# A change to a kernel

A Trainium2 kernel in raw Bass. Each change is traced through the code before it is run; then its result is given, and at the end why.

## The inputs

From the reference program:

~~~python
D_MODEL = 1024
BATCH = 1
SEQ = 256
DEPTH = 2
GRID_W = 64
CTX_LEN = 256
N_MIXERS = 4
N_MOD = 9
BLOCK_Q = 128
ROPE_BASE = 10000.0
EPS = 1e-6
NEG_INF = -1e30
D_FF = 2816
GQA_HEADS = 16
GQA_KV_HEADS = 4
GQA_HEAD_DIM = 64
GQA_WINDOW = 128
DIFF_HEADS = 8
DIFF_HEAD_DIM = 64
HGRN_HEADS = 8
HGRN_KEY_DIM = 128
HGRN_VAL_DIM = D_MODEL // HGRN_HEADS
HGRN_CHUNK = 64
MLA_HEADS = 16
MLA_Q_LORA = 256
MLA_KV_LORA = 256
MLA_NOPE = 64
MLA_ROPE = 32
MLA_V_DIM = 64
RET_HEADS = 4
RET_DK = 128
RET_DV = 128
RET_CHUNK = 128
RET_THETA = 10000.0
DIL_HEADS = 8
DIL_DH = 64
DIL_PATTERNS = ((128, 1), (512, 4), (2048, 16))
DIL_BLOCK = 128
ROPE_THETA = 500000.0
ROT_DIM = DIL_DH // 4
GLA_HEADS = 4
GLA_DK = (D_MODEL // 2) // GLA_HEADS
GLA_DV = D_MODEL // GLA_HEADS
GLA_LOWRANK = 16
GLA_TAU = 16.0
GLA_CHUNK = 64
FFN_HIDDEN = 2816
EVEN_IN = sum(EVEN_SIZES)
EVEN_MIX = RET_HEADS * RET_DV + DIL_HEADS * DIL_DH
GLA_IN = sum(GLA_SIZES)
GLA_MIX = GLA_HEADS * GLA_DV
def setup_inputs(seed=0):
    out = dict(first_inputs(seed))
    for name, value in second_inputs(seed + 1).items():
        if name != "x":
            out[name + "_2"] = value
    return out
def setup_inputs(seed=0):
    import zlib
    import numpy as np
    out = dict(_drawn_inputs(seed))
    spreads = {}
    factors = {'gqa_sinks': 8.0, 'diff_subln_w': 2.794, 'gla_b_a_2': 2.782}
    for name, (base, spread) in spreads.items():
        noise = np.random.default_rng([zlib.crc32(name.encode()), seed]).standard_normal(out[name].shape)
        drawn = base * np.exp(spread * noise) if base else spread * noise
        out[name] = jnp.asarray(drawn.astype(out[name].dtype))
    for name, factor in factors.items():
        out[name] = (out[name] * factor).astype(out[name].dtype)
    return out
~~~

## The kernel

This version passes the check below. Parts that the changes do not touch are left out, as marked.

~~~python
import math
from contextlib import ExitStack
import numpy as np
import concourse.bass as bass
from concourse import mybir
F32 = mybir.dt.float32
F32R = mybir.dt.float32r
U32 = mybir.dt.uint32
ACTF = mybir.ActivationFunctionType
ALU = mybir.AluOpType
AX = mybir.AxisListType
P = 128
S = 256
D = 1024
DT = D // P
FF = 2816
FT = FF // P
KH = FT // 2
DOWN_K = (8, 8, 6)
NMOD = 9
EPS = 1e-6
NEG = -1e30
H_GQA, KV_GQA, HD = 16, 4, 64
H_DIFF = 8
LAMBDA_INIT = 0.8 - 0.6 * math.exp(-0.3 * 1)
H_RET, H_DIL = 4, 8
H_GLA, GLA_DV, GLA_C, GLA_R = 4, 256, 64, 16
ADA_FIRST = 20
ADA_TILES = NMOD * DT
def rope_rotation(dim, half, period):
    r = np.zeros((P, P), np.float32)
    for base in range(0, P, period):
        for block in range(0, dim, 2 * half):
            for j in range(half):
                lo, hi = base + block + j, base + block + half + j
                r[hi, lo] = -1.0
                r[lo, hi] = 1.0
    return r
def rope_angles(kind):
    pos = np.arange(S, dtype=np.float32)
    if kind == "axial":
# ... lines 42 to 44 left out
        return np.tile(ang, (1, 2)).T
# ... lines 46 to 52 left out
    return np.tile(one, (1, 2)).T
def constants():
    c = {}
    i, j = np.arange(S)[:, None], np.arange(S)[None, :]
    for kind in ("axial", "ret", "dil"):
# ... lines 58 to 83 left out
    c["gla_mask"] = np.tile(inside, (1, 2)).astype(np.uint32)
    return {k: np.ascontiguousarray(v.astype(v.dtype if v.dtype == np.uint32 else np.float32)) for k, v in c.items()}
COLS = {"norm_w": 48, "final_norm_w": 8, "ada_b": 144, "pre2": 16, "mix2": 16, "post2": 16, "final2": 8,
        "subln": 1, "sinks": 16}
COL_AT = dict(zip(COLS, np.cumsum([0] + list(COLS.values()))[:-1].tolist()))
N_COLS = sum(COLS.values())
class Gemm:
    def __init__(self, kind, iters, k, t, src, rhs=None, ready=None, dst=None, gate=None, hid0=0, i0=0, ada=None):
        self.kind, self.iters, self.k, self.t, self.src, self.rhs, self.ready = kind, iters, k, t, src, rhs, ready
        self.dst, self.gate, self.hid0, self.i0 = dst, gate, hid0, i0
        self.ada = ada
        self.order = [("a" if kind == "ada" else "w", b) for b in range(4)]
        self.down = kind == "res" and k == FT
        if self.down:
            self.order = [("w", b) for b in range(12)]
        self.n = len(self.order)
        self.p0 = self.e0 = self.r0 = self.a0 = 0
        self.norm = None
        self.tiles = 4
    def depth(self, j):
        return DOWN_K[self.order[j][1] % 3] if self.down else DT
def build(nc, A):
    ctx = ExitStack()
    with ctx:
        def sem(name):
            return ctx.enter_context(nc.semaphore(name))
        def sb(name, shape, dt=F32, stack=ctx):
            return stack.enter_context(nc.sbuf_tensor(name, shape, dt))
        xT = sb("xT", [P, DT, 2 * S])
        XH = sb("XH", [P, DT, 2 * S], F32R)
        XL = sb("XL", [P, DT, 2 * S], F32R)
        raw = sb("raw", [P, 4, DT, P])
        WH = sb("WH", [P, 4, DT, P], F32R)
        WL = sb("WL", [P, 4, DT, P], F32R)
        mods = sb("mods", [P, 2 * ADA_TILES, 2])
        scaleA = sb("scaleA", [P, 2, 3, DT, 2])
        gates = sb("gates", [P, 2, 3, DT, 2])
        halves = sb("halves", [P, 2, DT])
        cols = sb("cols", [P, N_COLS])
        csil = sb("csil", [P, DT, 2])
        c_all = sb("c_all", [P, 2, D])
        a_rows = sb("a_rows", [P, 2, D])
        a_prod = sb("a_prod", [P, D], mybir.dt.bfloat16)
        a_acc = sb("a_acc", [P, 4, 2])
        c4 = sb("c4", [P, DT, 4], F32R)
        ones_d = sb("ones_d", [P, P])
        ones_e = sb("ones_e", [P, P])
        ones_1 = sb("ones_1", [P, P])
        ident = sb("ident", [P, P])
        sq = sb("sq", [P, 2, 2 * S])
        rstd = sb("rstd", [P, 2 * S])
        tn = sb("tn", [P, 2, 2 * S])
        sg = sb("sg", [P, 2, 2 * S])
        fold = sb("fold", [4, 2])
        sums = sq[0:4, 0, :]
        hf = tn
        eps = sb("eps", [P, 1])
        token = sb("token", [P, 16])
        root_seed = sb("root_seed", [P, 1])
        def arena(*specs):
            stack = ExitStack()
            got = [sb(n, s, d, stack) for n, s, d in specs]
            stack.close()
            return got
        HH, HL = arena(("HH", [P, FT, 2 * S], F32R), ("HL", [P, FT, 2 * S], F32R))
        att_tiles = lambda n: [(f"{n}_s", [P, 4, 512], F32), (f"{n}_p", [P, 2, 512], F32),
                               (f"{n}_pt", [P, 2, 512], F32), (f"{n}_small", [P, 64, 8], F32)]
        rope_t = lambda n: [(f"{n}_cos", [P, S], F32), (f"{n}_sin", [P, S], F32), (f"{n}_rot", [P, P], F32)]
        (g_proj, g_ks, g_vn, g_o, g_mask, g_maskr, g_identr, g_swap, g_rt, g_rc, g_nsink, g_cos, g_sin, g_rot, g_p, g_pt,
         g_max, g_nm, g_es, g_den) = arena(
            ("g_proj", [P, 12, 2 * S], F32), ("g_ks", [P, 2, 2 * S], F32), ("g_vn", [P, 4, KV_GQA, HD + 2], F32),
            ("g_o", [P, 4, 1024], F32), ("g_mask", [P, 2, P], F32), ("g_maskr", [P, 2, P], F32R), ("g_identr", [P, P], F32R),
            ("g_swap", [P, P], F32), ("g_rt", [P, 2, 2 * S], F32), ("g_rc", [P, 2, 2 * S], F32),
            ("g_nsink", [P, 16], F32), *rope_t("g"),
            ("g_p", [P, 2, 2, 512], F32), ("g_pt", [P, 2, 2, 512], F32), ("g_max", [P, 2, 4], F32),
# ... lines 159 to 177 left out
        psum = ctx.enter_context(nc.psum_tensor("bank", [P, 8, 512], F32))
        bank = [psum[:, i, :] for i in range(8)]
# ... lines 180 to 198 left out
        res_done = sem("res_done")
        hid_high = sem("hid_high")
        hid_low = sem("hid_low")
        sq_ready = sem("sq_ready")
        sq_sum = sem("sq_sum")
# ... lines 204 to 212 left out
        def rows(w):
            return w.rearrange("(k p) n -> p k n", p=P)
        gemms = []
        state = {"p0": 0, "e0": 0, "r0": 0, "norms": 0, "hid": 0, "split": 0, "a0": 0}
        steps = []
        def add(g):
            g.p0, g.e0, g.r0, g.a0 = state["p0"], state["e0"], state["r0"], state["a0"]
            state["p0"] += g.n * g.iters
            if g.kind == "res":
                state["r0"] += 4 * g.iters
            elif g.kind != "ada":
                state["e0"] += g.iters
            if g.ada is not None:
                state["a0"] += g.iters
            gemms.append(g)
            steps.append(("gemm", g))
            return g
        def wide(weights, slot):
            return weights[:, slot, 0:DT, :].rearrange("p (k c) n -> p k (c n)", k=2)
        def x_in(k, t):
            return XH[:, k, 0:t], XL[:, k, 0:t]
        def hid_in(k, t):
            return HH[:, k, 0:t], HL[:, k, 0:t]
        def norm(t, weight, shift=None, mode="split"):
            n = dict(i=state["norms"], t=t, weight=weight, shift=shift, mode=mode, h0=state["split"],
                     last=gemms[-1] if gemms[-1].kind == "res" and steps[-1][0] != "norm" else None)
            state["norms"] += 1
            state["split"] += DT if mode == "split" else 0
            if n["last"]:
                n["last"].norm = n
            steps.append(("norm", n))
            return n
        def ada_norm(l, n, t):
            return norm(t, lambda k, half: scaleA[:, l, n, k, half:half + 1],
                        lambda k, half: mods[:, l * ADA_TILES + 3 * n * DT + k, half:half + 1])
        def plain_norm(name, l, mode="split"):
            at = COL_AT[name] + DT * l
            return norm(S, lambda k, half: cols[:, at + k:at + k + 1], None, mode)
        def at(name, d):
            return A[name][bass.ds(d, 1), :, :, :].rearrange("o p k n -> (o p) k n")
        def ada_src(i, b, tile):
            return at(f"ada_w{b}", i + tile // 4)
        def ffn(n, t, gate, wg, wu, wd, ada=((KH, None),)):
            ready, hid0, i0 = (lambda k: (n_low, n["h0"] + k + 1)), state["hid"], 0
            for iters, tile in ada:
                def src(i, kind, b, i0=i0):
                    return at((wg, wu)[b % 2], i * 2 + (2 * i0 + b // 2))
# ... lines 260 to 266 left out
            steps.append(("ffn_end", None))
        def proj(n, w, iters, t, dst, col0=0):
            return add(Gemm("proj", iters, DT, t, lambda i, _, b: at(w, i * 4 + (col0 // P + b)),
                            x_in, lambda k: (n_low, n["h0"] + k + 1), dst=dst))
        def out_proj(w, t, ready, gate):
            return add(Gemm("res", 2, DT, t, lambda i, _, b: at(w, i * 4 + b),
                            x_in, ready, gate=gate))
# ... lines 274 to 279 left out
        def mixer(m, n, projs, w_out, t, gate):
            steps.append(("mix_start", m))
            for w, iters, tt, dst, col0 in projs:
                proj(n, w, iters, tt, dst, col0)
            steps.append(("mix", m))
            out_proj(w_out, t, mix_ready[m], gate)
        def derive(t0, t1):
            steps.append(("derive", (t0, t1)))
# ... lines 288 to 317 left out
        def four_on(g, i, j, after):
            if j + 4 < g.n:
                return g, i, j + 4
            return (*after, j + 4 - g.n) if after else None
        following = {id(g): nxt for g, nxt in zip(gemms, gemms[1:] + [None])}
        def res_tile(g, i, b):
            return i * 4 + (b // 3 if g.down else b)
        def d_bank(g, b):
            return (b // 3 if g.down else b) % 2
        def x_ready(n, k):
            g = n["last"]
            return g.r0 + k + 3
        G_JOBS = [(p, t) for p in range(H_GQA // 2) for t in range(3)]
        def gqa_q(p, m, t):
            return g_proj[64 * m:64 * m + 64, p, t * P:(t + 1) * P]
        def gqa_k(p, m):
            kv = p // 2
            return (g_proj[:, 8 + kv // 2, :] if kv % 2 == m else g_ks[:, kv // 2, :])[64 * m:64 * m + 64, :]
        def gqa_logits(s):
            b = 2 * (s % 2)
            if G_JOBS[s][1] == 2:
                return psum[:, b:b + 2, :].rearrange("p m (t n) -> p m t n", t=2)
            return psum[:, b:b + 2, :].rearrange("p m (t n) -> p m t n", t=1)
        def gqa_small(tile, s):
            return tile[:, s % 2, 0:4] if G_JOBS[s][1] == 2 else tile[:, s % 2, 0:2]
        def gqa_out(s):
            n = 4 if G_JOBS[s][1] == 2 else 2
            return bank[6 + s % 2][:, 0:n * (HD + 2)].rearrange("p (j d) -> p j d", d=HD + 2)
        g_sem = {n: sem("gqa_" + n) for n in ("consts", "vones", "roped_cos", "scores", "nm", "es_in", "exp", "es", "turned", "pt",
                                              "o_done", "o_read", "x_turned", "x_high")}
        def diff_jobs():
            jobs = []
            for h in range(H_DIFF):
                for t in range(2):
                    jobs.append(dict(
                        maps=[(d_q[64 * m:64 * m + 64, h, t * P:(t + 1) * P], d_kv[64 * m:64 * m + 64, h, :]) for m in range(2)],
                        nk=512, mask=d_zero[:, :].to_broadcast([P, 512]), head=None, v=[d_vn[:, j, h * P:(h + 1) * P] for j in range(4)],
                        o=h, t=t, c0=h * P, width=P, last=False))
            return jobs
        def dil_jobs():
            jobs = []
            for h in range(H_DIL):
                qb = 64 * (h % 2)
                for t in range(2):
                    jobs.append(dict(
                        maps=[(r_proj[qb:qb + 64, 16 + h // 2, t * P:(t + 1) * P], r_proj[qb:qb + 64, 20 + h // 2, :])],
                        nk=256, mask=r_dmask[:, t, :], head=None,
                        v=[r_vn[:, j, 512 + h * 64:512 + h * 64 + 64] for j in range(2)],
                        o=h // 2, t=t, c0=h * 64, width=64, last=(h % 2 == 1 and t == 1)))
            return jobs
        class Att:
            def __init__(self, name, jobs, tiles, cols_o, onat, sink=False, x0=0, out=None, squares=None):
                self.jobs, (self.s, self.p, self.pt, self.small) = jobs, tiles
                self.cols, self.sink, self.onat, self.x0, self.squares = cols_o, sink, onat, x0, squares
# ... lines 372 to 383 left out
            def logits(self, s, m=0):
                return self.s[:, (2 * (s % 2) + m) if len(self.jobs[s]["maps"]) == 2 else s % 4, 0:self.jobs[s]["nk"]]
# ... lines 386 to 421 left out
        def stat_of(h, values):
            if h.joined:
                return values[:, 0:S].rearrange("p (o n) -> p o n", o=1).to_broadcast([P, 2, S])
            return values.rearrange("p (e n) -> p e n", e=2)
        class HeadNorm:
            def __init__(self, name, data, chunks, joined, gate, x0, out):
                self.data, self.chunks, self.joined, self.gate, self.x0, self.out = data, chunks, joined, gate, x0, out
                self.mean = sem(f"{name}_mean")
                self.centred = sem(f"{name}_centred")
                self.squared = sem(f"{name}_squared")
                self.var = sem(f"{name}_var")
                self.root = sem(f"{name}_root")
                self.gated = sem(f"{name}_gated")
                self.high = sem(f"{name}_high")
                self.sig = sem(f"{name}_sig")
# ... lines 437 to 445 left out
        for kind, what in steps:
# ... lines 447 to 463 left out
        def _(sp):
            for g in gemms:
                def load(i):
                    for j, (kind, b) in enumerate(g.order):
                        if g.p0 > 0 or not isinstance(i, int):
                            sp.wait_ge(split_done, i * g.n + (g.p0 + j - 3))
                        sp.dma_start(raw[:, j % 4, 0:g.depth(j), :] if kind == "w" else wide(raw, j % 4), g.src(i, kind, b)).then_inc(raw_ready[j % 4], 16)
                load(0)
                with sp.Fori(1, g.iters) as i:
                    load(i)
        @block.gpsimd
        def _(pool):
            pool.dma_start(cols[:, :], A["cols"]).then_inc(in_loaded, 16)
            pool.dma_start(csil[:, :, :], A["c_cols"]).then_inc(in_loaded, 16)
            pool.dma_start(ident[:, :], A["ident"]).then_inc(in_loaded, 16)
            pool.dma_start(c_all[:, :, :], A["c_all"]).then_inc(call_loaded, 16)
            pool.dma_start(xT[:, :, :], A["xT"].rearrange("(k p) n -> p k n", p=P)).then_inc(x_loaded, 16)
            def load_tables(m):
                pool.wait_ge(arena_free, turn_before_mix[m])
                for dst, name in consts[m]:
                    if name is None:
                        pool.wait_ge(gs["zero"], 1)
                        pool.dma_start(a_wr[:, :, 0:GLA_R], A["gla_w_low"]).then_inc(tables, 16)
                    else:
                        src = A[name]
                        d = dst[tuple([slice(None)] * len(dst.shape))]
                        pool.dma_start(d, src).then_inc(tables, 16)
            def gqa_cos():
                pool.wait_ge(tables, tables_at[0])
                pool.wait_ge(act_bank, 2 * (last_proj[0].e0 + last_proj[0].iters) + 2)
                pool.wait_ge(dve_bank, 2 * (last_proj[0].e0 + last_proj[0].iters) + 2)
                for n, (src, tile, _, cos, _) in enumerate(ropes[0]):
                    if n >= 2:
                        pool.wait_ge(roped[0], n - 1)
                    nc.gpsimd.tensor_tensor(g_rc[:, n % 2, :].rearrange("p (e n) -> p e n", e=2), src[:, tile:tile + 2, 0:S],
                                            cos[:, :].rearrange("p (o n) -> p o n", o=1).to_broadcast([P, 2, S]),
                                            ALU.mult).then_inc(g_sem["roped_cos"], 1)
            def ada_load(g):
                for t in range(g.ada - ADA_FIRST, g.ada - ADA_FIRST + 4 * g.iters):
                    if t > 1:
                        pool.wait_ge(ada_sum, 2 * t)
                    pool.dma_start(a_rows[:, t % 2, :].rearrange("p (k n) -> p k n", k=DT), at("ada_t", t)).then_inc(ada_in[t % 2], 16)
            for kind, what in steps:
                if kind == "gemm" and what.kind == "up" and what.ada is not None:
                    ada_load(what)
                if kind == "mix_start":
                    load_tables(what)
                if kind == "mix" and what == 0:
                    gqa_cos()
            pool.wait_ge(tables, tables_at[3])
        @block.tensor
        def _(pe):
            pe.wait_ge(setup_done, 1)
            pe.wait_ge(c_high, 1)
            pe.wait_ge(c_low, 1)
            pe.wait_ge(fold_ready, 1)
            def ada_piece(g, i, j, b):
                pe.wait_ge(split_done, i * g.n + (g.p0 + j + 1))
                if b == 0 and (g.a0 > 0 or not isinstance(i, int)):
                    pe.wait_ge(ada_rows, i + g.a0)
                for k in range(2):
                    c = c4[:, 2 * b + k, :]
                    nc.tensor.matmul(bank[7][0:4, :], c, wide(WH, j % 4)[:, k, :], start=(b == 0 and k == 0), stop=False)
                    last = nc.tensor.matmul(bank[7][0:4, :], c, wide(WL, j % 4)[:, k, :], start=False, stop=(b == 3 and k == 1))
                last.then_inc(piece_done, 1)
            def ada_turn(g, i):
                pe.wait_ge(ada_rows, i + (g.a0 + 1))
                if g.a0 > 0 or not isinstance(i, int):
                    pe.wait_ge(ada_out, i + g.a0)
                for c in range(4):
                    last = nc.tensor.matmul(bank[6][:, 2 * c:2 * c + 2], sums[:, c * P:(c + 1) * P], fold[:, :], start=True, stop=True)
                last.then_inc(ada_turned, 1)
            def three(g, j, b, k, start, stop):
                high, low = g.rhs(k + (DT * (b % 3) if g.down else 0), g.t)
                o = (bank[4 + (b // 3 if g.down else b) % 2] if g.kind == "res" else bank[b])[:, 0:g.t]
                nc.tensor.matmul(o, WH[:, j % 4, k, :], high, start=start, stop=False)
                nc.tensor.matmul(o, WH[:, j % 4, k, :], low, start=False, stop=False)
                return nc.tensor.matmul(o, WL[:, j % 4, k, :], high, start=False, stop=stop)
            def piece(g, i, j, b, first):
                a = b % 2
                pe.wait_ge(split_done, i * g.n + (g.p0 + j + 1))
                d, part = (b // 3, b % 3) if g.down else (b, 0)
                final = part == 2 or not g.down
                if g.kind == "res":
                    if part == 0:
                        pe.wait_ge(res_done, 4 * i + (g.r0 + d + 1))
                else:
                    pe.wait_ge(dve_bank if a else act_bank, 2 * (g.e0 + i) + (1 + b // 2))
                for k in range(g.depth(j)):
                    if first and g.kind == "res" and d == 0:
                        pe.wait_ge(*g.ready(k + DT * part))
                    last = three(g, j, b, k, k == 0 and part == 0, k == g.depth(j) - 1 and final)
                last.then_inc(piece_done, 1)
            def fresh_pieces(g, group):
                for k in range(DT):
                    for n, (j, b) in enumerate(group):
                        if k == 0:
                            pe.wait_ge(split_done, g.p0 + j + 1)
                            pe.wait_ge(dve_bank if b % 2 else act_bank, 2 * g.e0 + (1 + b // 2))
                        if n == 0:
                            pe.wait_ge(*g.ready(k))
                        last = three(g, j, b, k, k == 0, k == DT - 1)
                        if k == DT - 1:
                            last.then_inc(piece_done, 1)
            def square_sum(n, at, slot=None):
                pe.wait_ge(sq_ready, at + (DT * n["i"] + 1))
                nc.tensor.matmul(bank[6][:, 0:n["t"]], ones_d[:, :], sq[:, at % 2 if slot is None else slot, 0:n["t"]],
                                 start=slot is None and at == 0, stop=slot is None and at == DT - 1).then_inc(sq_sum, 1)
            def gemm(g):
                def turn(i, first):
                    tile = 0
                    for j, (kind, b) in enumerate(g.order):
                        if kind == "w":
                            piece(g, i, j, b, first)
                            if g.norm and (b % 3 == 2 or not g.down):
                                if tile or not first:
                                    square_sum(g.norm, g.tiles * i + tile - 1, None if first else (tile - 1) % 2)
                                tile += 1
                        else:
                            ada_piece(g, i, j, b)
                    if g.kind == "ada":
                        ada_turn(g, i)
                if g.kind in ("up", "proj"):
                    fresh_pieces(g, [(j, b) for j, (_, b) in enumerate(g.order)][:3])
                    piece(g, 0, 3, 3, True)
                else:
                    turn(0, True)
                with pe.Fori(1, g.iters) as i:
                    turn(i, False)
                if g.norm:
                    square_sum(g.norm, DT - 1)
            def norm_sums(n):
                if n["last"]:
                    return
                for k in range(DT):
                    square_sum(n, k)
            def banks_free(g):
                pe.wait_ge(act_bank, 2 * (g.e0 + g.iters) + 2)
                pe.wait_ge(dve_bank, 2 * (g.e0 + g.iters) + 2)
                pe.wait_ge(res_done, g.r0 + 2)
            def rotate(m):
                for n, (src, tile, rot, _, _) in enumerate(ropes[m]):
                    if n >= 4:
                        pe.wait_ge(rot_read[m], n - 3)
                    nc.tensor.matmul(bank[n % 4][:, 0:S], rot[:, :], src[:, tile, 0:S], start=True,
                                     stop=True).then_inc(rot_done[m], 1)
            def turn_v(m):
                for n, (blocks, _) in enumerate(v_groups(m)):
                    if n >= 2:
                        pe.wait_ge(v_stored[m], n - 1)
                    for j, blk in enumerate(blocks):
                        last = nc.tensor.transpose(bank[6 + n % 2][:, j * P:(j + 1) * P], blk, ident[:, :])
                    last.then_inc(v_turned[m], 1)
            def attention(a):
                jobs, n = a.jobs, len(a.jobs)
                for s in range(n + 5):
                    if s < n:
# ... lines 621 to 623 left out
                        for m, (q, k) in enumerate(j["maps"]):
                            nc.tensor.matmul(bank[2 * (s % 2) + m][:, 0:j["nk"]], q, k, start=True,
                                             stop=True).then_inc(a.scores, 1)
                    if 2 <= s < n + 2:
                        j = jobs[s - 2]
                        two = len(j["maps"]) == 2
                        pe.wait_ge(a.norm if two else a.exp, s - 1)
                        if s >= 4:
                            pe.wait_ge(a.pt_ready, s - 3)
# ... lines 633 to 659 left out
                def stat(c, src, b, done):
                    if h.joined:
                        for e in range(2):
                            last = nc.tensor.matmul(bank[b][:, 0:S], ones_e[:, :], src[:, e, :], start=(e == 0), stop=(e == 1))
                    else:
                        last = nc.tensor.matmul(bank[b][:, 0:w], ones_e[:, :], src, start=True, stop=True)
                    last.then_inc(done, 1)
# ... lines 667 to 696 left out
            def gqa_turn(s):
                pe.wait_ge(g_sem["exp"], s + 1)
                if s >= 1:
                    pe.wait_ge(g_sem["pt"], s)
                if s >= 5 and s % 3 == 2:
                    pe.wait_ge(mix_out[0], (s - 5) // 3 + 1)
                for m in range(2):
                    for c in range(4):
                        last = nc.tensor.transpose(bank[4 + m][:, c * P:(c + 1) * P], g_p[:, s % 2, m, c * P:(c + 1) * P], ident[:, :])
                last.then_inc(g_sem["turned"], 1)
# ... lines 707 to 720 left out
            def gqa_pair_out(p):
                pe.wait_ge(g_sem["o_read"], 3 * p + 3)
                pe.wait_ge(g_sem["pt"], min(3 * p + 5, len(G_JOBS)))
                for t in range(4):
                    last = nc.tensor.transpose(bank[4][:, t * P:(t + 1) * P], g_o[:, t, p * P:(p + 1) * P], ident[:, :])
                last.then_inc(g_sem["x_turned"], 1)
            def mix0():
                pe.wait_ge(tables, tables_at[0])
                banks_free(last_proj[0])
                for n, (src, tile, rot, _, _) in enumerate(ropes[0]):
                    if n >= 4:
                        pe.wait_ge(rot_read[0], n - 3)
                    nc.tensor.matmul(bank[n % 4].rearrange("p (e n) -> p e n", e=2), rot[:, :], src[:, tile:tile + 2, 0:S], start=True,
                                     stop=True).then_inc(rot_done[0], 1)
                turn_v(0)
                for i in range(2):
                    pe.wait_ge(roped[0], 1)
                    nc.tensor.matmul(bank[4 + i][:, :], g_swap[:, :], g_proj[:, 8 + i, :], start=True, stop=True).then_inc(kswap, 1)
                pe.wait_ge(kswap_stored, 2)
                pe.wait_ge(v_stored[0], 2)
# ... lines 741 to 754 left out
            def mix1():
                pe.wait_ge(tables, tables_at[1])
                banks_free(last_proj[1])
                pe.wait_ge(lam_prod, 1)
                nc.tensor.matmul(bank[4][:, 0:2], ones_1[0:64, :], d_lw[0:64, 8:10], start=True, stop=True).then_inc(lam_sum, 1)
                rotate(1)
                turn_v(1)
# ... lines 762 to 772 left out
            def mix2():
# ... lines 774 to 779 left out
                for h in range(H_RET):
# ... lines 781 to 783 left out
                    nc.tensor.matmul(bank[h % 2][:, 0:256], k[:, 0:P], q[:, 0:256], start=True, stop=True)
                    nc.tensor.matmul(bank[h % 2][:, 256:384], k[:, P:256], q[:, P:256], start=True, stop=True).then_inc(ret_scores, 1)
                    pe.wait_ge(ret_masked, h + 1)
                    if h >= 2:
# ... lines 788 to 790 left out
                    nc.tensor.matmul(o[:, P:256], r_vn[:, 1, h * P:(h + 1) * P], r_sm[:, h % 2, 256:384], start=False,
                                     stop=True).then_inc(ret_o, 1)
                pe.wait_ge(mix_in[2], H_RET)
                head_norm(hn[2])
                pe.wait_ge(hn[2].gated, 2)
                attention(dil)
            def mix3():
# ... lines 798 to 806 left out
                for t in range(2):
                    nc.tensor.matmul(bank[t][:, :], a_low[:, t * P:(t + 1) * P], a_w2[:, :], start=True, stop=False)
                    nc.tensor.matmul(bank[t][:, :], ones_1[0:1, :], a_ba[:, :], start=False, stop=True).then_inc(gs["z"], 1)
                turn_v(3)
                pe.wait_ge(gs["la"], 1)
# ... lines 812 to 824 left out
                for h in range(H_GLA):
# ... lines 826 to 836 left out
                    for n in range(3):
                        b0 = (n % 2) * 64
                        nc.tensor.matmul(bank[2 + n][:, 0:256], a_kn[b0:b0 + 64, n // 2, h * P:(h + 1) * P],
                                         a_vn[b0:b0 + 64, n // 2, h * 256:(h + 1) * 256], start=True, stop=True).then_inc(gs["kv"], 1)
                    pe.wait_ge(gs["sm"], h + 1)
                    pe.wait_ge(gs["st"], 3 * h + 3)
# ... lines 843 to 866 left out
        def _(act):
            count = [0]
            def link(ins):
                count[0] += 1
                ins.then_inc(act_self, 1)
                act.wait_ge(act_self, count[0])
# ... lines 873 to 877 left out
            def high(g, i, j):
                q, b = i * g.n + (g.p0 + j), j % 4
                act.wait_ge(raw_ready[b], i * (4 * g.n) + (g.p0 // 4 + j // 4 + 1) * 16)
                if g.p0 + j > 3 or not isinstance(i, int) or i > 0:
                    act.wait_ge(piece_done, q - 3)
                nc.scalar.activation(WH[:, b, 0:g.depth(j), :], raw[:, b, 0:g.depth(j), :], ACTF.Copy).then_inc(h_done, 1)
            for b in range(4):
                high(gemms[0], 0, b)
            def body(g, i, after):
                q = i * g.n + g.p0
                t = g.t
                for j, (kind, b) in enumerate(g.order):
                    if kind == "a":
                        if four_on(g, i, j, after):
                            high(*four_on(g, i, j, after))
                        continue
                    if g.kind == "up" and b % 2 == 0:
                        act.wait_ge(piece_done, q + (j + 1))
                        nc.scalar.activation(sg[:, b // 2, 0:t], bank[b][:, 0:t], ACTF.Silu).then_inc(act_bank, 1)
                    if g.kind == "proj" and b % 2 == 0:
                        act.wait_ge(piece_done, q + (j + 1))
                        nc.scalar.activation(g.dst[:, bass.ds(i * 4 + b, 1), 0:t], bank[b][:, 0:t].rearrange("p (o n) -> p o n", o=1),
                                             ACTF.Copy).then_inc(act_bank, 1)
                    if g.kind == "up" and b == 2:
                        hidden(g, i, 0)
                    if four_on(g, i, j, after):
                        high(*four_on(g, i, j, after))
                    if g.norm and (b % 3 == 2 or not g.down):
                        square(g.norm, res_tile(g, 0, b), res_tile(g, i, b))
                    if g.kind == "up" and b == 3:
                        hidden(g, i, 1)
            def square(n, k, d):
                t = n["t"]
                act.wait_ge(res_done, d + x_ready(n, 0))
                act.wait_ge(sq_sum, d + (DT * n["i"] - 1))
                x = xT[:, bass.ds(d, 1), 0:t].rearrange("p o n -> p (o n)")
                nc.scalar.activation(sq[:, k % 2, 0:t], x, ACTF.Square).then_inc(sq_ready, 1)
            def hidden(g, i, half):
                f = i * 2 + (2 * g.i0 + half)
                act.wait_ge(dve_bank, 2 * (g.e0 + i) + (3 + half))
                nc.scalar.activation(HH[:, bass.ds(f, 1), 0:g.t], hf[:, half:half + 1, 0:g.t], ACTF.Copy).then_inc(hid_high, 1)
            def gemm(g):
                if g.kind == "up":
                    if g.ada == ADA_FIRST:
                        act.wait_ge(call_loaded, 16)
                        nc.scalar.activation(c_all[:, :, :], c_all[:, :, :], ACTF.Silu).then_inc(call_ready, 1)
                    act.wait_ge(arena_free, turn[0])
                if g.kind == "proj":
                    act.wait_ge(arena_free, turn[0])
                with act.Fori(0, g.iters - 1) as i:
                    body(g, i, (g, i + 1))
                nxt = following[id(g)]
                if g.norm:
                    nc.scalar.activation(root_seed[:, :], eps[:, :], ACTF.Sqrt)
                body(g, g.iters - 1, (nxt, 0) if nxt else None)
            def norm_act(n):
                t = n["t"]
                for k in range(DT if not n["last"] else 0):
                    if k == 0 and n["i"] == 0:
                        act.wait_ge(x_loaded, 16)
                        act.wait_ge(ada_out, ADA_FIRST // 4)
                    if k == 0 and n["i"] > 0:
                        act.wait_ge(n_mul, DT * n["i"])
                    if k >= 2 or n["i"] > 0:
                        act.wait_ge(sq_sum, DT * n["i"] + k - 1)
                    nc.scalar.activation(sq[:, k % 2, 0:t], xT[:, k, 0:t], ACTF.Square).then_inc(sq_ready, 1)
                act.wait_ge(sq_sum, DT * n["i"] + DT)
                nc.scalar.activation(rstd[:, 0:t], bank[6][:, 0:t], ACTF.Sqrt, bias=eps[:, 0:1]).then_inc(n_root, 1)
                if n["mode"] != "split":
                    return
                for k in range(DT):
                    act.wait_ge(n_mul, DT * n["i"] + k + 1)
# ... lines 950 to 956 left out
            def store_v(m):
                for n, (_, dst) in enumerate(v_groups(m)):
                    act.wait_ge(v_turned[m], n + 1)
                    nc.scalar.activation(dst, bank[6 + n % 2][:, :].rearrange("p (g n) -> p g n", g=4), ACTF.Copy).then_inc(v_stored[m], 1)
            def attention(a):
                jobs, n = a.jobs, len(a.jobs)
                for s in range(n + 6):
# ... lines 964 to 977 left out
                    if a.squares is not None and 5 <= s < n + 5:
# ... lines 979 to 983 left out
                        nc.scalar.activation(sq[:, (i // 4) % 2, (i % 4) * P:(i % 4 + 1) * P], a.onat[:, j["t"], j["c0"]:j["c0"] + P],
                                             ACTF.Square, accum_out=a.squares[:, j["t"] * 8 + j["o"]:j["t"] * 8 + j["o"] + 1]).then_inc(a.squared, 1)
                    if a.squares is None and s >= 6 and jobs[s - 6]["last"]:
                        o = jobs[s - 6]["o"]
                        act.wait_ge(a.o_turned, o + 1)
                        nc.scalar.activation(XH[:, a.x0 + o, 0:a.cols], bank[1 + 2 * (o % 2)][:, 0:a.cols], ACTF.Copy).then_inc(a.o_high, 1)
            def head_norm(h):
                def squares(c):
                    act.wait_ge(h.centred, c + 1)
                    if c >= 2:
                        act.wait_ge(h.var, c - 1)
                    nc.scalar.activation(sq[:, c % 2, :].rearrange("p (e n) -> p e n", e=2), h.data[:, 2 * c:2 * c + 2, :],
                                         ACTF.Square).then_inc(h.squared, 1)
                    src, t0 = h.gate
                    if c >= 2:
                        act.wait_ge(h.gated, c - 1)
                    nc.scalar.activation(sg[:, c % 2, :].rearrange("p (e n) -> p e n", e=2),
                                         src[:, t0 + 2 * c:t0 + 2 * c + 2, :], ACTF.Silu).then_inc(h.sig, 1)
# ... lines 1002 to 1011 left out
            def mix0():
                act.wait_ge(act_bank, 2 * (last_proj[0].e0 + last_proj[0].iters) + 2)
                store_v(0)
                for i in range(2):
# ... lines 1016 to 1043 left out
            def pair_high(p):
                act.wait_ge(g_sem["x_turned"], p + 1)
                nc.scalar.activation(XH[:, p, :], bank[4][:, :], ACTF.Copy).then_inc(g_sem["x_high"], 1)
            def mix1():
                act.wait_ge(lam_sum, 1)
                nc.scalar.activation(d_lw[:, 10:12], bank[4][:, 0:2], ACTF.Exp).then_inc(lam_exp, 1)
                store_v(1)
                attention(dif)
                act.wait_ge(dif.squared, len(dif.jobs))
                nc.scalar.activation(d_ss[:, :], d_ss[:, :], ACTF.Sqrt, scale=1.0 / P, bias=eps[:, 0:1]).then_inc(dif_root, 1)
                for i in range(4):
                    act.wait_ge(dif_turned, i + 1)
                    nc.scalar.activation(XH[:, 2 * i:2 * i + 2, 0:S], bank[i][:, :].rearrange("p (e n) -> p e n", e=2), ACTF.Copy,
                                         scale=d_lw[:, 0:1]).then_inc(dif_high, 1)
            def mix2():
                store_v(2)
                for h in range(H_RET):
                    act.wait_ge(ret_o, h + 1)
                    nc.scalar.activation(r_o[:, h, :], bank[2 + h % 2][:, 0:256], ACTF.Copy).then_inc(mix_in[2], 1)
                head_norm(hn[2])
                attention(dil)
# ... lines 1065 to 1097 left out
            act.wait_ge(n_mul, DT * state["norms"])
            act.dma_start(A["out"].rearrange("(k p) n -> p k n", p=P), xT[:, :, 0:S]).then_inc(out_done, 16)
            act.wait_ge(out_done, 16)
        @block.vector
        def _(dve):
            count = [0]
            def link(ins):
                count[0] += 1
                ins.then_inc(dve_self, 1)
                dve.wait_ge(dve_self, count[0])
            turns = [0]
            def release():
                turns[0] += 1
                nc.vector.memset(token[:, turns[0]:turns[0] + 1], 0.0).then_inc(arena_free, 1)
# ... lines 1112 to 1115 left out
            nc.vector.memset(halves[:, 0, :], 0.5).then_inc(dve_bank, 2)
            nc.vector.memset(halves[:, 1, :], 1.0).then_inc(res_done, 2)
            nc.vector.memset(token[:, 0:1], 0.0).then_inc(act_bank, 2)
            nc.vector.memset(a_acc[:, :, :], 0.0).then_inc(ada_sum, 2)
            def low(g, i, j):
                b = j % 4
                dve.wait_ge(h_done, i * g.n + (g.p0 + j + 1))
                d = g.depth(j)
                nc.vector.tensor_tensor(WL[:, b, 0:d, :], raw[:, b, 0:d, :], WH[:, b, 0:d, :].bitcast(F32),
                                        ALU.subtract).then_inc(split_done, 1)
            ab = COL_AT["ada_b"]
            def ada_copy(g, i, j):
                dve.wait_ge(piece_done, i * g.n + (g.p0 + j + 1))
                nc.vector.tensor_copy(sums[:, :], bank[7][0:4, :]).then_inc(ada_rows, 1)
            def ada_dot(g, i, b):
                dve.wait_ge(ada_in[b % 2], i * 32 + ((g.ada - ADA_FIRST) // 2 + b // 2 + 1) * 16)
                if b == 0:
                    dve.wait_ge(ada_out, i + g.a0)
                for half in range(2):
                    dve.wait_ge(ada_sum, i * 8 + (2 * (g.ada - ADA_FIRST + b) + half + 2))
                    nc.vector.tensor_tensor_reduce(out=a_prod[:, :], in0=a_rows[:, b % 2, :], in1=c_all[:, half, :], scale=1.0,
                                                          scalar=0.0, op0=ALU.mult, op1=ALU.add, accum_out=a_acc[:, b, half:half + 1]).then_inc(ada_sum, 1)
            def ada_keep(g, i):
                tile = i * 4 + g.ada
                dve.wait_ge(ada_sum, i * 8 + (2 * (g.ada - ADA_FIRST) + 10))
                bias = cols[:, bass.ds(tile + ab, 4)].rearrange("p (n o) -> p n o", o=1).to_broadcast([P, 4, 2])
                nc.vector.tensor_tensor(mods[:, bass.ds(tile, 4), :], a_acc[:, :, :], bias, ALU.add).then_inc(ada_out, 1)
            def ada_store(g, i):
                tile = i * 4 + g.ada
                dve.wait_ge(ada_turned, i + (g.a0 + 1))
                bias = cols[:, bass.ds(tile + ab, 4)].rearrange("p (n o) -> p n o", o=1).to_broadcast([P, 4, 2])
                nc.vector.tensor_tensor(mods[:, bass.ds(tile, 4), :], bank[6][:, 0:8].rearrange("p (n o) -> p n o", o=2),
                                        bias, ALU.add).then_inc(ada_out, 1)
            def derive(t0, t1):
                dve.wait_ge(ada_out, t1 // 4)
# ... lines 1151 to 1163 left out
            nc.vector.tensor_tensor(c4[:, :, 2:4], csil[:, :, :], c4[:, :, 0:2].bitcast(F32), ALU.subtract).then_inc(c_low, 1)
            nc.vector.tensor_tensor(fold[:, :], ident[0:4, 0:2], ident[0:4, 2:4], ALU.add).then_inc(fold_ready, 1)
            release()
            for b in range(4):
                low(gemms[0], 0, b)
            def body(g, i, after):
                q, t = i * g.n + g.p0, g.t
                for j, (kind, b) in enumerate(g.order):
                    if kind == "a":
                        if b == 3:
                            ada_copy(g, i, j)
                        if four_on(g, i, j, after):
                            low(*four_on(g, i, j, after))
                        continue
                    if g.kind == "up":
                        half = b // 2
                        if b % 2:
                            dve.wait_ge(piece_done, q + (j + 1))
                            dve.wait_ge(act_bank, 2 * (g.e0 + i) + (3 + half))
                            dve.wait_ge(hid_low, i * 2 + (g.hid0 + 2 * g.i0 + half + 1))
                            nc.vector.tensor_tensor(hf[:, half, 0:t], sg[:, half, 0:t], bank[b][:, 0:t], ALU.mult).then_inc(dve_bank, 1)
                    if g.kind == "proj" and b % 2:
                        dve.wait_ge(piece_done, q + (j + 1))
                        nc.vector.tensor_copy(g.dst[:, bass.ds(i * 4 + b, 1), 0:t],
                                              bank[b][:, 0:t].rearrange("p (o n) -> p o n", o=1)).then_inc(dve_bank, 1)
                    if g.kind == "res" and (b % 3 == 2 or not g.down):
                        dve.wait_ge(piece_done, q + (j + 1))
                        d = res_tile(g, i, b)
                        src = bank[4 + d_bank(g, b)]
                        for half in range(t // S):
                            cs = slice(half * S, half * S + S)
                            x = xT[:, bass.ds(d, 1), cs]
                            last = nc.vector.scalar_tensor_tensor(
                                out=x, in0=src[:, cs].rearrange("p (o n) -> p o n", o=1), scalar=g.gate(d, half), in1=x,
                                op0=ALU.mult, op1=ALU.add)
                        last.then_inc(res_done, 1)
                    if g.kind == "up" and b == 2:
                        hidden_low(g, i, 0)
                    if four_on(g, i, j, after):
                        low(*four_on(g, i, j, after))
                    if g.kind == "up" and g.ada is not None:
                        ada_dot(g, i, b)
                    if g.kind == "up" and b == 3:
                        hidden_low(g, i, 1)
                if g.kind == "ada":
                    ada_store(g, i)
                elif g.ada is not None:
                    ada_keep(g, i)
            def hidden_low(g, i, half):
                f = i * 2 + (2 * g.i0 + half)
                dve.wait_ge(hid_high, g.hid0 + f + 1)
                nc.vector.tensor_tensor(HL[:, bass.ds(f, 1), 0:g.t], hf[:, half:half + 1, 0:g.t],
                                        HH[:, bass.ds(f, 1), 0:g.t].bitcast(F32), ALU.subtract).then_inc(hid_low, 1)
            def gemm(g):
                if g.kind == "up" and g.ada == ADA_FIRST:
                    dve.wait_ge(call_ready, 1)
                with dve.Fori(0, g.iters - 1) as i:
                    body(g, i, (g, i + 1))
                nxt = following[id(g)]
                body(g, g.iters - 1, (nxt, 0) if nxt else None)
# ... lines 1224 to 1229 left out
                def scaled(k):
                    if n["mode"] == "split" and k >= 2:
                        dve.wait_ge(n_low, n["h0"] + k - 1)
                    for half in range(t // S):
                        cs = slice(half * S, half * S + S)
                        dst = tn[:, k % 2, cs] if n["mode"] == "split" else xT[:, k, cs]
                        last = nc.vector.scalar_tensor_tensor(out=dst, in0=xT[:, k, cs], scalar=n["weight"](k, half),
                                                              in1=rstd[:, cs], op0=ALU.mult, op1=ALU.mult)
                    last.then_inc(n_mul, 1)
                def rest(k):
                    dve.wait_ge(n_high, n["h0"] + k + 1)
                    if n["shift"]:
                        for half in range(t // S):
                            cs = slice(half * S, half * S + S)
                            last = nc.vector.scalar_tensor_tensor(
                                out=XL[:, k, cs], in0=tn[:, k % 2, cs], scalar=n["shift"](k, half),
                                in1=XH[:, k, cs].bitcast(F32), op0=ALU.add, op1=ALU.subtract)
                    else:
                        last = nc.vector.tensor_tensor(XL[:, k, 0:t], tn[:, k % 2, 0:t], XH[:, k, 0:t].bitcast(F32), ALU.subtract)
                    last.then_inc(n_low, 1)
# ... lines 1250 to 1258 left out
            def rotate(m):
                tmp = rope_tmp[m]
                dve.wait_ge(tables, tables_at[m])
                for n, (src, tile, _, cos, sin) in enumerate(ropes[m]):
                    dve.wait_ge(rot_done[m], n + 1)
                    x = src[:, tile, 0:S]
                    if n >= 2:
                        dve.wait_ge(roped[m], n - 1)
                    nc.vector.tensor_tensor(tmp[:, n % 2, :], bank[n % 4][:, 0:S], sin[:, :], ALU.mult).then_inc(rot_read[m], 1)
                    link(nc.vector.tensor_tensor(x, x, cos[:, :], ALU.mult))
                    nc.vector.tensor_tensor(x, x, tmp[:, n % 2, :], ALU.add).then_inc(roped[m], 1)
            def attention(a):
                jobs, n = a.jobs, len(a.jobs)
# ... lines 1272 to 1315 left out
                def centre(c):
                    d = h.data[:, 2 * c:2 * c + 2, :]
                    dve.wait_ge(h.mean, c + 1)
                    nc.vector.tensor_tensor(d, d, stat_of(h, bank[c % 2][:, :]), ALU.subtract).then_inc(h.centred, 1)
# ... lines 1320 to 1367 left out
            def gqa_pair_low(p):
                dve.wait_ge(g_sem["x_high"], p + 1)
                nc.vector.tensor_tensor(XL[:, p, :], bank[4][:, :], XH[:, p, :].bitcast(F32), ALU.subtract).then_inc(mix_out[0], 1)
# ... lines 1371 to 1421 left out
            def mix2():
                rotate(2)
                for h in range(H_RET):
                    dve.wait_ge(ret_scores, h + 1)
                    if h >= 2:
                        dve.wait_ge(ret_o, h - 1)
                    nc.vector.tensor_tensor(r_sm[:, h % 2, :], bank[h % 2][:, 0:384], r_mask[:, h, :], ALU.mult).then_inc(ret_masked, 1)
                head_norm(hn[2])
                attention(dil)
# ... lines 1431 to 1490 left out
_PLAIN = ["gqa_w_in", "gqa_w_out", "diff_w_in", "diff_w_out", "ab_w_in_2", "ab_w_out_2", "gla_w_out_2"]
def tiled(w, k, n=P):
    w = np.asarray(w)
    w = w.reshape(w.shape[0] // (k * P), k, P, w.shape[1] // n, n)
    return np.ascontiguousarray(w.transpose(3, 0, 2, 1, 4).reshape(-1, P, k, n))
def kernel(**inputs):
    import concourse.bacc as bacc
    from concourse.bass_utils import run_bass_kernel_spmd as run
    def col(a):
        return np.asarray(a).reshape(-1, P).T
# ... lines 1501 to 1531 left out
    A = {n: nc.dram_tensor(f"in_{n}", a.shape, mybir.dt.from_np(a.dtype), kind="ExternalInput").ap() for n, a in arrays.items()}
    A["out"] = nc.dram_tensor("out_T", (D, S), F32, kind="ExternalOutput").ap()
# ... lines 1534 to 1537 left out
~~~

## The check

Each version is built for the chip and then run in the instruction-level simulator with its race detector on. The run must end, and the outputs must be finite and agree with the reference within bounds. A version can fail by a data race, a semaphore race, a deadlock, NaN or inf, wrong values, a read of memory that it has not written, or a refusal by the build. The simulator fills memory that was never written with NaN and refuses most reads of bytes that still belong to an earlier tile.

## Change 1, to the kernel above

~~~diff
--- before.py
+++ after.py
@@ -134,6 +134,7 @@
         rstd = sb("rstd", [P, 2 * S])
         tn = sb("tn", [P, 2, 2 * S])
         sg = sb("sg", [P, 2, 2 * S])
+        sq_acc = sb("sq_acc", [P, 2 * S])
         fold = sb("fold", [4, 2])
         sums = sq[0:4, 0, :]
         hf = tn
@@ -503,7 +504,19 @@
                     if t > 1:
                         pool.wait_ge(ada_sum, 2 * t)
                     pool.dma_start(a_rows[:, t % 2, :].rearrange("p (k n) -> p k n", k=DT), at("ada_t", t)).then_inc(ada_in[t % 2], 16)
+            def gather_squares(n):
+                t = n["t"]
+                for k in range(1, DT - 1):
+                    pool.wait_ge(sq_ready, DT * n["i"] + k + 1)
+                    if k == 1:
+                        pool.wait_ge(sq_sum, DT * n["i"])
+                    else:
+                        pool.wait_ge(sq_sum, DT * n["i"] + k)
+                    nc.gpsimd.tensor_tensor(sq_acc[:, 0:t], sq[:, 0, 0:t] if k == 1 else sq_acc[:, 0:t], sq[:, k % 2, 0:t],
+                                            ALU.add).then_inc(sq_sum, 2 if k == 1 else 1)
             for kind, what in steps:
+                if kind == "gemm" and what.norm:
+                    gather_squares(what.norm)
                 if kind == "gemm" and what.kind == "up" and what.ada is not None:
                     ada_load(what)
                 if kind == "mix_start":
@@ -565,20 +578,21 @@
                         last = three(g, j, b, k, k == 0, k == DT - 1)
                         if k == DT - 1:
                             last.then_inc(piece_done, 1)
-            def square_sum(n, at, slot=None):
-                pe.wait_ge(sq_ready, at + (DT * n["i"] + 1))
-                nc.tensor.matmul(bank[6][:, 0:n["t"]], ones_d[:, :], sq[:, at % 2 if slot is None else slot, 0:n["t"]],
-                                 start=slot is None and at == 0, stop=slot is None and at == DT - 1).then_inc(sq_sum, 1)
+            def square_sum(n, k):
+                pe.wait_ge(sq_ready, DT * n["i"] + k + 1)
+                nc.tensor.matmul(bank[6][:, 0:n["t"]], ones_d[:, :], sq[:, k % 2, 0:n["t"]],
+                                 start=k == 0, stop=k == DT - 1).then_inc(sq_sum, 1)
+            def gathered_sum(n):
+                pe.wait_ge(sq_sum, DT * n["i"] + DT - 1)
+                nc.tensor.matmul(bank[6][:, 0:n["t"]], ones_d[:, :], sq_acc[:, 0:n["t"]], start=True, stop=False)
+                pe.wait_ge(sq_ready, DT * n["i"] + DT)
+                nc.tensor.matmul(bank[6][:, 0:n["t"]], ones_d[:, :], sq[:, (DT - 1) % 2, 0:n["t"]],
+                                 start=False, stop=True).then_inc(sq_sum, 1)
             def gemm(g):
                 def turn(i, first):
-                    tile = 0
                     for j, (kind, b) in enumerate(g.order):
                         if kind == "w":
                             piece(g, i, j, b, first)
-                            if g.norm and (b % 3 == 2 or not g.down):
-                                if tile or not first:
-                                    square_sum(g.norm, g.tiles * i + tile - 1, None if first else (tile - 1) % 2)
-                                tile += 1
                         else:
                             ada_piece(g, i, j, b)
                     if g.kind == "ada":
@@ -591,7 +605,7 @@
                 with pe.Fori(1, g.iters) as i:
                     turn(i, False)
                 if g.norm:
-                    square_sum(g.norm, DT - 1)
+                    gathered_sum(g.norm)
             def norm_sums(n):
                 if n["last"]:
                     return
~~~

### Trace

1. The diff, hunk by hunk.
- Hunk 1 adds `sq_acc = sb("sq_acc", [P, 2 * S])`, fp32, 2048 bytes per partition.
- Hunk 2 adds `gather_squares` on GpSimd. It reads `sq` and `sq_acc`, writes `sq_acc`, waits on `sq_ready` and `sq_sum`, and increments `sq_sum` by 2 and then by 1 five times. It is called in step order for each gemm with a `norm`.
- Hunk 3 drops the `slot` form of `square_sum`, adds `gathered_sum` (bank 6, `sq_acc`, `sq[:, 1]`), and removes the interleaved sums from `turn`.
- Hunk 4 calls `gathered_sum(g.norm)` after the loop.

2. Space. The persistent tensors in bytes per partition:
- `xT`, `XH`, `XL`: 49152. `raw`, `WH`, `WL`: 49152.
- `mods` 1152, `scaleA` 384, `gates` 384, `halves` 64, `cols` 273*4 = 1092, `csil` 64: 3140.
- `c_all` 8192, `a_rows` 8192, `a_prod` 2048, `a_acc` 32, `c4` 128: 18592.
- Four 128-wide constants: 2048. `sq` 4096, `rstd` 2048, `tn` 4096, `sg` 4096: 14336.
- `fold` 8, `eps` 4, `token` 64, `root_seed` 4: 80.

The sum is 136500. The FFN arena `HH` plus `HL` is 2*22*512*4 = 90112, giving 226612 before the change and 228660 after. The Trainium skill's SBUF page gives 224 KiB active, which is 229376, so 716 bytes remain. Rounding the small tensors to 32 bytes costs about 108 more, leaving about 608. The same page's 208 KiB after descriptor scratch is 212992, already exceeded by the passing code, so that full carveout is not in force in this build. How much is reserved, and how large the other arenas are, stands in lines left out. The sum of the printed tensors fits; a residual risk stays.

3. Does the `sq_sum` count per norm remain 8? Let B = 8*`n["i"]`. On GpSimd, k = 1 waits `sq_ready` B+2 and `sq_sum` B and adds 2, giving B+2. k = 2 waits B+3 and B+2, giving B+3. k = 4 waits B+5 and B+4, giving B+5. k = 6 waits B+7 and B+6, giving B+7. TensorE then waits `DT * n["i"] + DT - 1` = B+7 and its second matmul gives B+8. The total is 8, so `norm_act`'s wait for `DT * n["i"] + DT` is met by the final matmul.

4. Can a square overwrite a slot still to be read? `square` waits `act.wait_ge(sq_sum, d + (DT * n["i"] - 1))`.
- d = 0 and d = 1 wait B-1 and B, and fill slots 0 and 1.
- d = 2 waits B+1. The value skips from B to B+2, so it passes only after the k = 1 add has read both slots.
- d = 3 waits B+2 and overwrites slot 1, read by the same add.
- d = 4 waits B+3, which the k = 2 add reaches after reading slot 0.
- d = 7 waits B+6, reached by the k = 5 add, the last reader of slot 1 before it.

The increment of 2 is what closes this: with d = 2 and d = 3 both needing the first add, no wait is short or unreachable.

5. Do the loop indices agree with static k on GpSimd? For an out-projection, `iters` is 2 with four tiles each, and `square(g.norm, res_tile(g, 0, b), res_tile(g, i, b))` takes the slot from k = 0..3 while d runs 0..7. Four is even, so k%2 equals d%2. In the down gemm a square fires at b = 2, 5, 8, 11, which are tiles 0..3 of each iteration. Eight increments of `sq_ready` arrive in tile order either way.

6. GpSimd to GpSimd through `sq_acc`. The skill's GPSIMD page says consecutive Pool instructions are no barrier between the Q7 cores. Each add k >= 2 waits B+k, exactly the value that the completion of add k-1 brings. The in-place add uses equal elementwise patterns, so it reads each element before replacing it. First read: k = 1 takes `sq[:, 0]` instead of `sq_acc`, so no unwritten byte of `sq_acc` is read. All of 0:t is then written, and the same `n["t"]` governs every access.

7. Reuse of `sq_acc` by the next gathered norm. Its k = 1 add waits for that norm's B, hence the closing TensorE increment of every earlier norm. That increment hangs on the second matmul; the TensorE page states that matmuls complete in program order, so the first matmul has finished reading `sq_acc`.

8. Could the mixture of TensorE and GpSimd increments on `sq_sum` satisfy a wait in another way? GpSimd cannot start before B, TensorE cannot finish the norm before B+7, and each GpSimd increment waits on the previous value. A norm without `last` has TensorE alone, and it follows TensorE's own earlier increments. Only one increment is possible at each value.

9. Bank 6. `gathered_sum` starts with `start=True`, then adds `sq[:, 1]` with `start=False`; no other bank-6 matmul lies between. The earlier norm's ScalarE read of bank 6 precedes this norm's squares in ScalarE order, which lead through `sq_ready`, the adds and `sq_sum` to TensorE. The sum is tiles 0..6 through `sq_acc` plus tile 7, with the same `ones_d` weighting, so only fp32 summation order changes. The second matmul's operand is guarded by `sq_ready` B+8.

10. Removed waits. The old sums made TensorE wait on `sq_ready` inside `turn`. Pieces still wait on `split_done`, and each tile's first piece on `res_done`, and they write only banks 4 and 5; `res_done` is the guard that protects those banks. ScalarE's square waits `d + x_ready(n, 0)`, that is `r0 + d + 3`, which with the initial 2 means tile d has been stored.

11. Can the new blocking of GpSimd deadlock? Squares come from ScalarE during the same gemm and depend on DVE and TensorE, which no longer wait for sums there. Later GpSimd work (`ada_load`, `load_tables`) belongs to later steps. An earlier `ada_load` ends with waits on `ada_sum` met by DVE inside its own up gemm; `gqa_cos` ends inside mix 0, ahead of its out-projection. Every queue follows the `steps` order.

12. Other users of `sq`. The DVE write `sums` occurs in the `ada` gemms, whose products `act.wait_ge(ada_out, ADA_FIRST // 4)` collects before the first norm, which is not gathered. Mixer writes on ScalarE follow its wait for B+8. GpSimd operands are all fp32 SBUF; its ban concerns PSUM, which it does not touch.

13. Weighing. Values, slots and ordering close. The riskiest new access is the ScalarE overwrite of `sq` at d = 2 and 3, closed by `then_inc(sq_sum, 2 if k == 1 else 1)`. The remaining doubt is the thin SBUF margin, where a refusal by the build is possible but not shown. The forecast is a pass.

Verdict before the run: it passes the check (chance of passing: 70 in 100).

### Result

The version was refused by the build.

~~~text
AssertionError: ran out of SBUF while allocating tensor HL (dt.float32r[128, 22, 512]); need 45056B, have 43456B (base=185888, top=229344)
  line 1548, in kernel: build(nc, A)
  line 149, in build: HH, HL = arena(("HH", [P, FT, 2 * S], F32R), ("HL", [P, FT, 2 * S], F32R))
  line 146, in arena: got = [sb(n, s, d, stack) for n, s, d in specs]
  line 111, in sb: return stack.enter_context(nc.sbuf_tensor(name, shape, dt))
~~~

## Trying a fix

The build places HL at base=185888, after HH. Up to top=229344 this leaves 43456 bytes, while HL needs 22*512*4 = 45056, so 1600 are missing. The line `sq_acc = sb("sq_acc", [P, 2 * S])` adds 512*4 = 2048 persistent bytes. Without it the base is 183840 and 43456 + 2048 = 45504 suffices, with 448 to spare. Step 2 therefore counted too little persistent space; allocations in left-out lines likely explain part of it. A repair must supply the sum's storage without new bytes. `rstd` has the same shape and dtype. It is idle while squares are gathered, and the following norm overwrites its columns 0:t anyway, after `sq_sum` reaches B+8. Shrinking a used tensor would instead alter other paths.

~~~diff
--- before.py
+++ after.py
@@ -135,5 +135,5 @@
         tn = sb("tn", [P, 2, 2 * S])
         sg = sb("sg", [P, 2, 2 * S])
-        sq_acc = sb("sq_acc", [P, 2 * S])
+        sq_acc = rstd
         fold = sb("fold", [4, 2])
         sums = sq[0:4, 0, :]
~~~

The base returns to 183840, so HL ends at 228896, below 229344. The new risk is sharing `rstd`. Earlier VectorE reads precede the `res_done` and ScalarE squares that release the first GpSimd add. The next ScalarE write waits for the closing matmul's `sq_sum` increment, after both matmuls. All `sq_sum` counts stay unchanged. A left-out mixer use of `rstd` should end before the output projection. A fault hidden behind the build refusal remains possible, but a pass is more likely. Chance of passing: 85 in 100.

The patched version passed the check.

The run confirms that the change builds and passes once its sum needs no bytes of its own; the patched version was not run on a chip. The patch cures the fault: the GpSimd gather and every count stay, and only the private storage is given up for shared `rstd`. That `rstd` is idle throughout the gathering rested in part on left-out lines, as the forecast said of the mixers. The guess before the patch, that allocations in left-out lines explain part of the missing space, does not hold for `build`: every line of `build` ahead of the allocation of `HL` is printed.

## Why change 1 failed

Tensors entered on the build's `ctx` stay allocated for the whole kernel, and each `arena(...)` must fit above them, below the top that the message names. That is the allocator's limit, not the nominal size on the Trainium skill's SBUF page. Before the change only the small room left above `HL` protected these lines, and any new persistent tensor larger than it is refused.

On a chip. The build refuses this version, so no program exists and nothing reaches a chip.

The trace in hindsight. Step 2 went wrong. Its printed sizes recount correctly: 138548 bytes with `sq_acc`, 228660 with the arena, about 608 spare after rounding. It then measured against the full 229376 and put no figure on anything else in the space, having rejected only the full 16 KiB carveout.

The message's base, less one arena half, puts the start of `HH` at 140832, which is 2284 above the printed sum. Rounding explains about 108; the other 2176 are not accounted for by the printed tensors. The top is 32 lower as well. 608 - 2176 - 32 is -1600, exactly the shortfall.

The change added 2048 bytes against roughly 2.6 KiB of nominal room, so anything uncounted above about 608 bytes decided the case. Step 2 noted the doubt, and step 13 named it again but still forecast a pass. The code does not print what takes the remaining bytes, and the lines of `build` left out all come after `HL`.

Steps 3 to 12, on counts, slots and ordering, could not be tested by the first run, since the build stopped first. The patched version keeps those counts and waits and passed, with `rstd` in place of the separate storage; the run did not test each step alone.

To carry over. When a change adds a persistent SBUF tensor beneath a large arena, compare its size with the room left after that arena. If the sum fits by only a few hundred bytes of the nominal 224 KiB, treat a refusal as likely, because space that the printed lines do not account for may exceed that margin.
